# A change to a kernel

A Trainium2 kernel in Tile. Each change is traced through the code before it is run; then its result is given, and at the end why.

## The inputs

From the reference program:

~~~python
D_MODEL = 1024
BATCH = 1
SEQ = 128
DEPTH = 1
DEC_BATCH = 1
DEC_SEQ = 2048
PAST_LEN = 128
GRID_W = 64
EPS = 1e-6
A_WIDTH = D_MODEL // 2
A_HEADS = 4
A_DV = A_WIDTH // A_HEADS
A_KWIDTH = A_WIDTH // 2
A_DK = A_KWIDTH // A_HEADS
A_RANK = 16
A_TAU = 16.0
A_CHUNK = 64
B_WIDTH = D_MODEL // 4
B_KSIZE = 31
C_WIDTH = D_MODEL // 4
C_HEADS = 4
C_HEAD_DIM = C_WIDTH // C_HEADS
C_CHUNK = 128
MIX_WIDTH = A_WIDTH + B_WIDTH + C_WIDTH
D_FF = 4 * D_MODEL
N_MOD = 6
IN_SPLITS = (
    A_KWIDTH,
    2 * A_KWIDTH,
    2 * A_KWIDTH + A_WIDTH,
    2 * A_KWIDTH + 2 * A_WIDTH,
    2 * A_KWIDTH + 2 * A_WIDTH + 2 * A_RANK,
    2 * A_KWIDTH + 2 * A_WIDTH + 2 * A_RANK + 2 * B_WIDTH,
)
IN_WIDTH = 2 * A_KWIDTH + 2 * A_WIDTH + 2 * A_RANK + 2 * B_WIDTH + 2 * C_WIDTH
kernel_name = "hybrid_gla_conformer_gmlp_diffusion_step"
_drawn_inputs = setup_inputs
def setup_inputs(seed: int = 0) -> dict:
    key = jax.random.key(seed)
    ks = jax.random.split(key, 32)
    f32 = jnp.float32
    L = DEPTH
    def nrm(k, shape, scale):
        return jax.random.normal(k, shape, f32) * scale
    return {
        "x_prompt": nrm(ks[0], (BATCH, SEQ, D_MODEL), 1.0),
        "x_sample": nrm(ks[1], (DEC_BATCH, DEC_SEQ, D_MODEL), 1.0),
        "c": nrm(ks[2], (DEC_BATCH, D_MODEL), 1.0),
        "state_gla": nrm(ks[3], (DEC_BATCH, DEPTH, 2, A_HEADS, A_DK, A_DV), 1.0),
        "c_ctx": nrm(ks[4], (D_MODEL,), 1.0),
        "w_mod": nrm(ks[5], (L, D_MODEL, N_MOD * D_MODEL), 0.5 * D_MODEL ** -0.5),
        "b_mod": nrm(ks[6], (L, N_MOD * D_MODEL), 0.05),
        "norm1_g": 1.0 + nrm(ks[7], (L, D_MODEL), 0.05),
        "w_in": nrm(ks[8], (L, D_MODEL, IN_WIDTH), D_MODEL ** -0.5),
        "w_a_gate": nrm(ks[9], (L, 2, A_RANK, A_KWIDTH), A_RANK ** -0.5),
        "b_a_gate": nrm(ks[10], (L, 2, A_KWIDTH), 0.5),
        "a_norm_g": 1.0 + nrm(ks[11], (L, A_DV), 0.05),
        "w_dw": nrm(ks[12], (L, B_KSIZE, 1, B_WIDTH), B_KSIZE ** -0.5),
        "b_ln_g": 1.0 + nrm(ks[13], (L, B_WIDTH), 0.05),
        "b_ln_b": nrm(ks[14], (L, B_WIDTH), 0.05),
        "c_ln_g": 1.0 + nrm(ks[15], (L, C_WIDTH), 0.05),
        "c_ln_b": nrm(ks[16], (L, C_WIDTH), 0.05),
        "w_s": nrm(ks[17], (L, C_HEADS, C_CHUNK, C_CHUNK), C_CHUNK ** -0.5),
        "b_s": 1.0 + nrm(ks[18], (L, C_HEADS, C_CHUNK), 0.1),
        "w_out": nrm(ks[19], (L, MIX_WIDTH, D_MODEL), MIX_WIDTH ** -0.5),
        "norm2_g": 1.0 + nrm(ks[20], (L, D_MODEL), 0.05),
        "w_ff1": nrm(ks[21], (L, D_MODEL, D_FF), D_MODEL ** -0.5),
        "w_ff2": nrm(ks[22], (L, D_FF, D_MODEL), D_FF ** -0.5),
        "final_g": 1.0 + nrm(ks[23], (D_MODEL,), 0.05),
    }
def setup_inputs(seed=0):
    import zlib
    import numpy as np
    out = dict(_drawn_inputs(seed))
    spreads = {}
    factors = {'state_gla': 8.0,
     'a_norm_g': 6.779,
     'b_ln_g': 8.0,
     'b_ln_b': 8.0,
     'c_ln_g': 8.0,
     'c_ln_b': 8.0,
     'b_s': 5.139,
     'norm2_g': 4.658}
    for name, (base, spread) in spreads.items():
        noise = np.random.default_rng([zlib.crc32(name.encode()), seed]).standard_normal(out[name].shape)
        drawn = base * np.exp(spread * noise) if base else spread * noise
        out[name] = __import__('jax').numpy.asarray(drawn.astype(out[name].dtype))
    for name, factor in factors.items():
        out[name] = (out[name] * factor).astype(out[name].dtype)
    return out
~~~

## The kernel

This version passes the check below. Parts that the changes do not touch are left out, as marked.

~~~python
from contextlib import ExitStack
import concourse.bass as bass
import concourse.tile as tile
from concourse import mybir
from concourse.masks import make_identity
from concourse._compat import with_exitstack
F32 = mybir.dt.float32
F32R = mybir.dt.float32r
U32 = mybir.dt.uint32
AF = mybir.ActivationFunctionType
ALU = mybir.AluOpType
AX = mybir.AxisListType
PSUM = bass.MemoryType.PSUM
DRAM = bass.MemoryType.DRAM
P = 128
D = 1024
KD = D // P
NT = 17
NTOK = NT * P
H = 4
# ... lines 21 to 26 left out
DFF = 4096
# ... lines 28 to 37 left out
def tile_hybrid(
# ... lines 39 to 42 left out
    w_s, b_s, w_out, norm2_g, w_ff1, w_ff2, final_g,
    y_prompt, y_sample, new_state,
):
    nc = tc.nc
    V, S, G, T = nc.vector, nc.scalar, nc.gpsimd, nc.tensor
    ld = nc.sync
    st = nc.gpsimd
    def x_rows(t):
        return x_prompt[0] if t == 0 else x_sample[0, (t - 1) * P:t * P, :]
    def y_rows(t):
        return y_prompt[0] if t == 0 else y_sample[0, (t - 1) * P:t * P, :]
    def act(out, in_, func, scale=1.0, bias=0.0, **kw):
        return S.activation(out=out, in_=in_, func=func, scale=scale, bias=bias, **kw)
    def stt(out, in0, scalar, in1, op0, op1):
        return V.scalar_tensor_tensor(out=out, in0=in0, scalar=scalar, in1=in1, op0=op0, op1=op1)
    dram = ctx.enter_context(tc.tile_pool(name="dram", bufs=1, space=DRAM))
    hT_d = [dram.tile([P, 2, D], F32R, name=f"hT_d{t}") for t in range(NT)]
    qd_d = [dram.tile([P, 512], F32, name=f"qd_d{t}") for t in range(NT)]
    oi_d = [dram.tile([P, 512], F32, name=f"oi_d{t}") for t in range(NT)]
    ss_d = [dram.tile([P, 512], F32, name=f"ss_d{n}") for n in range(2 * NT)]
    mix_d = [dram.tile([P, KD, P], F32, name=f"mix_d{t}") for t in range(NT)]
    x1_d = [dram.tile([P, D], F32, name=f"x1_d{t}") for t in range(NT)]
    gate_d = dram.tile([2, 2, KD, P], F32, name="gate_d")
# ... lines 66 to 72 stand in the diff
    dec = const.tile([P, NT, H, 2], F32, name="dec")
    mhalf = const.tile([P, H], F32, name="mhalf")
    V.memset(mhalf, -0.5)
    modc = const.tile([P, 32, 2], F32, name="modc")
    cols = const.tile([P, NCOL], F32, name="cols")
    bm, blg, blb, clg, g2, ang = (cols[:, a:b] for a, b in ((0, 48), (56, 58), (58, 60), (60, 62), (62, 70), (70, 71)))
    rawp = ctx.enter_context(tc.tile_pool(name="rawp", bufs=1))
    psp = ctx.enter_context(tc.tile_pool(name="psp", bufs=4, space=PSUM))
    xps = ctx.enter_context(ExitStack())
    xpp = xps.enter_context(tc.tile_pool(name="xpp", bufs=1))
    wps = ctx.enter_context(ExitStack())
    wp = wps.enter_context(tc.tile_pool(name="wp", bufs=1))
    hbs = ctx.enter_context(ExitStack())
    hb = hbs.enter_context(tc.tile_pool(name="hb", bufs=2, side="right"))
    def raw():
        return rawp.tile([P, D], F32, tag="raw", name="raw", bufs=3)
    def xp_tile():
        return xpp.tile([P, 1536], F32, tag="xp", name="xp", bufs=3)
    def cacc():
        return rawp.tile([P, D], F32, tag="cacc", name="cacc", bufs=2)
    def wtile(dt=F32R):
        return wp.tile([P, D], dt, tag="w", name="w", bufs=23)
    def hunit():
        return hb.tile([P, 2, D], F32R, name="hb"), hb.tile([P, D], F32, name="hc")
    def zbank():
        return psp.tile([P, 512], F32, tag="z", name="z", bufs=4)
    def gbank():
        return psp.tile([P, 512], F32, tag="g", name="g", bufs=4)
    def mm(out, lhsT, rhs, start=True, stop=True, read=False):
        tc.keep_in_program_order(T.matmul(out, lhsT, rhs, start=start, stop=stop, skip_group_check=read))
    def tr(out, in_, idn=None):
        tc.keep_in_program_order(T.transpose(out, in_, ident if idn is None else idn))
    def ld_in_order(out, in_):
        tc.keep_in_program_order(ld.dma_start(out=out, in_=in_))
    def mm_units(cols, lhs, rhs, done, bank=zbank):
        box = []
        def unit(k):
            if k == 0:
                box.append(bank())
            lh, ll = lhs(k)
            rh, rl = rhs(k)
            mm3(box[0][:, 0:cols], lh, ll, rh, rl, k == 0, k == KD - 1)
            if k == KD - 1:
                done(box[0])
        return [lambda k=k: unit(k) for k in range(KD)]
    def weave(units, items):
        items = sorted(items, key=lambda it: it[0])
        for i, u in enumerate(units):
            while items and items[0][0] <= i:
                items.pop(0)[1]()
            u()
        for _, f in items:
            f()
    def rstd_of(out, ss, n, eps=EPS):
        V.tensor_scalar(out, ss, 1.0 / n, eps, op0=ALU.mult, op1=ALU.add)
        G.tensor_tensor(out=out, in0=out, in1=mhalf[:, 0:out.shape[-1]], op=ALU.pow)
    def gelu2(out, ps, tmp):
        act(tmp, ps, AF.Square)
        stt(tmp, tmp, GELU_A, ps, ALU.add, ALU.mult)
        act(tmp, tmp, AF.Tanh, scale=GELU_S)
        stt(out, tmp, 1.0, ps, ALU.add, ALU.mult)
    def split(hi, lo, src, order=lambda inst: None):
        order(S.copy(out=hi, in_=src))
        order(V.tensor_tensor(out=lo, in0=src, in1=hi.bitcast(F32), op=ALU.subtract))
    def mm3(ps, lh, ll, rh, rl, first, last, read=False):
        mm(ps, lh, rh, first, False, read)
        mm(ps, lh, rl, False, False, read)
        mm(ps, ll, rh, False, last, read)
    def load_pair(w, k0, c0, hi, lo):
        rw = raw()
        ld.dma_start(out=rw.rearrange("p (k n) -> p k n", k=2),
                     in_=w[0, k0 * P:(k0 + 2) * P, c0:c0 + 512].rearrange("(k p) n -> p k n", p=P))
        split(hi, lo, rw)
    def pairs(w, c0, last=None):
        out = []
        def step(kp):
            hi = wtile()
            lo = last() if last is not None and kp == KD // 2 - 1 else wtile()
            load_pair(w, 2 * kp, c0, hi, lo)
            out.append((hi, lo))
        return out, [lambda kp=kp: step(kp) for kp in range(KD // 2)]
    def of_pairs(prs):
        def rhs(k):
            cs_ = slice(k % 2 * 512, (k % 2 + 1) * 512)
            return prs[k // 2][0][:, cs_], prs[k // 2][1][:, cs_]
        return rhs
    def of_unit(hu, a=0):
        def lhs(k):
            ks = slice(k * P, (k + 1) * P)
            return hu[:, a, ks], hu[:, a + 1, ks]
        return lhs
    with ExitStack() as p1:
        cp = p1.enter_context(tc.tile_pool(name="cp1", bufs=1))
        sb = p1.enter_context(tc.tile_pool(name="sb1", bufs=2))
        cs = cp.tile([16, P], F32, name="cs")
        ld_in_order(out=cs[0:8], in_=c_ctx.rearrange("(k p) -> k p", p=P))
        ld_in_order(out=cs[8:16], in_=c[0].rearrange("(k p) -> k p", p=P))
        sg0 = cp.tile([16, P], F32, name="sg0")
        first = S.activation(out=sg0, in_=cs, func=AF.Tanh, scale=0.5)
        with tc.issue_after(first.ins):
            S.preload_act_table_set("natural_log_exp_and_others")
        V.tensor_scalar(sg0, sg0, 0.5, 0.5, op0=ALU.mult, op1=ALU.add)
        V.tensor_tensor(out=sg0, in0=sg0, in1=cs, op=ALU.mult)
        pc = gbank()
# ... lines 177 to 179 left out
        V.tensor_copy(out=sc[:, :, 0:2], in_=pc[:, 0:16].rearrange("p (c k) -> p k c", c=2))
        def prep_load(t, buf, tmp):
            xn = buf()[:, 0:D]
            (ld_in_order if t < 3 else ld.dma_start)(out=xn, in_=x_rows(t))
            ssq = sb.tile([P, 1], F32, name="ssq", bufs=4)
            act(tmp()[:, 0:D], xn, AF.Square, accum_out=ssq)
            rstd_of(ssq, ssq, D)
            V.tensor_scalar(xn, xn, ssq, None, op0=ALU.mult)
# ... lines 188 to 190 left out
        def prep_half(xn, hu, cd, half):
            pt = gbank()
            hu, hf = hu
            for kk in range(4):
                k = half * 4 + kk
                tr(pt[:, kk * P:(kk + 1) * P], xn[:, k * P:(k + 1) * P])
            for kk in range(4):
                k = half * 4 + kk
                o_, i_ = hf[:, k * P:(k + 1) * P], pt[:, kk * P:(kk + 1) * P]
                act(o_, i_, AF.Identity, scale=s1[:, k, cd:cd + 1], bias=sh1[:, k, cd:cd + 1])
            ks = slice(half * 512, (half + 1) * 512)
            split(hu[:, 0, ks], hu[:, 1, ks], hf[:, ks])
        def prep_start(q):
            pt = gbank()
# ... lines 205 to 209 left out
            def finish(t):
                hu, hf = hus[t]
                for kk in range(2):
                    k = 2 * q + kk
                    o_, i_ = hf[:, k * P:(k + 1) * P], pt[:, (2 * t + kk) * P:(2 * t + kk + 1) * P]
                    if kk:
                        r = V.tensor_scalar(o_, i_, s1[:, k, t:t + 1], sh1[:, k, t:t + 1], op0=ALU.mult, op1=ALU.add)
                    else:
                        r = act(o_, i_, AF.Identity, scale=s1[:, k, t:t + 1], bias=sh1[:, k, t:t + 1])
                    tc.keep_in_program_order(r)
                ks = slice(q * 256, (q + 1) * 256)
                split(hu[:, 0, ks], hu[:, 1, ks], hf[:, ks], tc.keep_in_program_order)
                if q % 2:
                    ks = slice(q // 2 * 512, (q // 2 + 1) * 512)
                    st.dma_start(out=hT_d[t][:, :, ks], in_=hu[:, :, ks])
            return finish
        def prep(t, xn):
            hu = hunit()
            def half(kh):
                prep_half(xn, hu, 0 if t == 0 else 1, kh)
                if kh == 1 and t < NT - 2:
                    st.dma_start(out=hT_d[t], in_=hu[0])
            return hu, [lambda: half(0), lambda: half(1)]
# ... lines 233 to 236 left out
        def load_w1(k):
            rw = xp_tile()
            ld_in_order(out=rw[:, 0:768], in_=w_in[0, k * P:(k + 1) * P, 0:768])
            ld_in_order(out=rw[:, 784:1040], in_=w_in[0, k * P:(k + 1) * P, 768:1024])
            for i, o in ((0, 768), (1, 1040)):
                G.tensor_copy(out=rw[:, o:o + 16], in_=rlr[:, k, i * 16:(i + 1) * 16])
            if k % 2 == 0:
                qkw.append((wtile(), wtile()))
            for i in range(4 * k, 4 * k + 4):
                if i % 3 == 0:
                    vw.append(wtile())
            def halves():
                for i in range(2):
                    split(v_piece(4 * k + 2 * i), v_piece(4 * k + 2 * i + 1), rw[:, 512 + i * 272:784 + i * 272],
                          tc.keep_in_program_order)
                qs = slice(k % 2 * 512, (k % 2 + 1) * 512)
                split(qkw[k // 2][0][:, qs], qkw[k // 2][1][:, qs], rw[:, 0:512], tc.keep_in_program_order)
# ... lines 254 to 261 left out
        def mod1(q):
# ... lines 263 to 271 left out
            def step(ks=range(KD)):
# ... lines 273 to 378 left out
        def gla1(t, banks=[zbank] * 3):
# ... lines 380 to 391 left out
            def qk_done(pz):
                qk = w["qk"] = sb.tile([P, 2, H, 2, DK], F32, name="qk", bufs=1)
                for a in (1, 0):
                    src = pz[:, a * 256:(a + 1) * 256].rearrange("p (h k) -> p h k", h=H).unsqueeze(2) \
# ... lines 396 to 400 left out
            units = (mm_units(272, lhs, v_rhs(0), v_done(0), banks[0]) + mm_units(272, lhs, v_rhs(1), v_done(1), banks[1])
# ... lines 402 to 469 left out
            def increments():
                pd = w["pd"] = [gbank() for _ in range(2)]
                for h in range(H):
                    hs = slice(h * P, (h + 1) * P)
# ... lines 474 to 478 left out
            def state(cc):
# ... lines 480 to 483 left out
                for h in range(H):
                    hs = slice(h * P, (h + 1) * P)
# ... lines 486 to 492 left out
                if n == 1:
                    for h in range(H):
                        hs = slice(h * P, (h + 1) * P)
# ... lines 496 to 522 left out
        units, early, late = gla1(0)
# ... lines 524 to 545 left out
        ld_in_order(out=rlr, in_=w_in[0, :, C_LR:C_LR + 32].rearrange("(k p) n -> p k n", p=P))
# ... lines 547 to 568 left out
        for t in range(1, NT):
            items = late
            if t == 1:
                units = units1[2 * KD:]
                items = list(zip((0, 3, 4.5), early + late[:1]))
                early = list(zip((1, 4), early1))
                late = (list(zip((1, 3, 5, 7, 10), late[1:])) + list(zip((5, 8, 15, 12, 17, 17), late1)))
            else:
                units, early, late = gla1(t)
                early = list(zip((16.5, 20), early))
            if t + 1 < NT:
                hus[t + 1], steps = prep(t + 1, xns[t + 1])
                items = items + list(zip((4, 6) if t == 1 else (3, 10.5), steps))
            if t + 2 < NT:
                xns[t + 2] = prep_load(t + 2, xp_tile, xp_tile)
            items = items + early
# ... lines 585 to 602 left out
        banks = []
        lhs = of_unit(hus[NT - 1][0])
        units = mm_units(512, lhs, of_pairs(gw), banks.append) + mm_units(512, lhs, of_pairs(uvw), banks.append)
# ... lines 606 to 608 left out
    for half in range(2):
# ... lines 610 to 616 left out
    def tunit(dt=F32R):
        return tp[0].tile([P, D], dt, tag="T", name="T", bufs=18)
    def gate_row(dst, g, cd):
        ld.dma_start(out=dst, in_=gate_d[g, cd:cd + 1].rearrange("o k p -> o (k p)").broadcast_to([P, D]))
# ... lines 621 to 629 left out
        ld_in_order(out=mt, in_=mix_d[t].rearrange("p k t -> p (k t)"))
        x1 = wtile(F32)
        ld_in_order(out=x1, in_=x_rows(t))
# ... lines 633 to 639 left out
    def out_proj(t):
# ... lines 641 to 645 left out
        tmp = raw() if t == 0 else wtile(F32) if t == NT - 1 else tunit(F32)
        def done(half):
            def f(pz):
                fs = slice(half * 512, (half + 1) * 512)
                V.tensor_tensor(out=tmp[:, fs], in0=pz, in1=g1rows[cd][:, fs], op=ALU.mult)
                V.tensor_tensor(out=x1[:, fs], in0=tmp[:, fs], in1=x1[:, fs], op=ALU.add)
                if half == 1:
                    st.dma_start(out=x1_d[t], in_=x1)
                    ssq = const.tile([P, 1], F32, name="ssq3", bufs=2)
# ... lines 655 to 661 left out
        units = []
        for half in range(2):
            units += mm_units(512, lhs, of_pairs(wo[half]), done(half))
        hs = []
# ... lines 666 to 691 left out
        V.tensor_tensor(out=cb[0][:, 1], in0=b12, in1=b11, op=ALU.subtract)
        V.tensor_tensor(out=cb[0][:, 0], in0=b22, in1=cb[0][:, 1], op=ALU.subtract)
        V.tensor_tensor(out=cb[1][:, 0], in0=b22, in1=b12, op=ALU.subtract)
        V.tensor_tensor(out=cb[1][:, 1], in0=b21, in1=cb[0][:, 0], op=ALU.subtract)
        st.dma_start(out=dst[:, 5, :, js], in_=b22)
        st.dma_start(out=dst[:, 2:4, :, js], in_=cb[0])
# ... lines 698 to 701 left out
    with ExitStack() as p2:
# ... lines 703 to 705 left out
        ld.dma_start(out=bsr, in_=b_s[0:1])
# ... lines 707 to 721 left out
        def mixing_const():
            pt = gbank()
            for h in range(H):
                o_ = pt[(h % 2) * 64:(h % 2 + 1) * 64, (h // 2) * P:(h // 2 + 1) * P]
# ... lines 726 to 736 left out
        class Conv:
# ... lines 738 to 746 left out
            def put(self, t, src):
                r = self.tiles.index(t) * P // self.rw
                n = P // self.rw
                for ct in range(2):
                    S.copy(out=self.xp[:, ct, r:r + n, PAD:PAD + self.rw],
                           in_=src[:, ct * P:(ct + 1) * P].rearrange("p (r w) -> p r w", r=n))
            def steps(self):
                nt = len(self.tiles) * P
                def tap(ct, w):
                    if ct == 0 and w == 0:
                        self.acc = cacc().rearrange("p (c n) -> p c n", c=2)
                    o_ = self.acc[:, ct, 0:nt].rearrange("p (r w) -> p r w", r=self.nr)
# ... lines 759 to 764 left out
                def norm(j):
                    js = slice(j * P, (j + 1) * P)
                    pc = gbank()
                    for ct in range(2):
                        tr(pc[:, ct * P:(ct + 1) * P], self.acc[:, ct, js])
                    tmp = raw()
                    yb = tmp[:, 0:256]
                    normalize(yb, pc[:, 0:256], EPS)
                    self.tmp[j] = tmp
                def silu(j):
                    t = self.tiles[j]
                    tmp = self.tmp[j]
# ... lines 777 to 791 left out
        class ConvQueue:
            def __init__(self):
                self.groups, self.due, self.slot, self.credit = [], [], 0, 0.0
            def add(self, conv):
                taps, norms = conv.steps()
                self.groups.append((conv.tiles, taps, norms))
            def tick(self, rate):
# ... lines 799 to 802 left out
                while self.groups:
                    tiles, taps, norms = self.groups[0]
# ... lines 805 to 824 left out
        def attn2(t):
# ... lines 826 to 828 left out
            else:
                hu = hunit()
                st.dma_start(out=hu[0], in_=hT_d[t])
            w = {}
            sg = sb2.tile([P, 512], F32, name="sg")
            def g_done(pz):
                act(sg, pz, AF.Tanh, scale=0.5)
                stt(sg, sg, 1.0, pz, ALU.add, ALU.mult)
# ... lines 837 to 840 left out
            def glu_done(pz):
                ag = w["ag"] = sb2.tile([P, 256], F32, name="ag")
                act(ag, pz[:, 256:512], AF.Tanh, scale=0.5)
                stt(ag, ag, 1.0, pz[:, 0:256], ALU.add, ALU.mult)
            qd = hu[1][:, 0:512].rearrange("p (h t) -> p h t", h=H)
            ld.dma_start(out=hu[1][:, 0:512], in_=qd_d[t])
            oi = hu[1][:, 512:1024]
            ld.dma_start(out=oi, in_=oi_d[t])
            rs = {}
            for cc in (1, 0):
                rs[cc] = sb2.tile([P, 512], F32, name="r", bufs=4)
                ld.dma_start(out=rs[cc], in_=ss_d[2 * t + cc])
            def scan(cc):
# ... lines 854 to 856 left out
                if t > 0:
                    if r_next is not None:
                        tn, cn = (n + 1) // 2, (n + 1) % 2
                        f = sb2.tile([P, H, P], F32, name="fs", bufs=1)[64:128]
                        G.tensor_tensor(out=f, in0=r_next[64:128].rearrange("p (h v) -> p h v", h=H),
                                        in1=dec[64:128, tn, :, cn:cn + 1].broadcast_to([64, H, P]), op=ALU.mult)
                        G.tensor_tensor(out=r[64:128].rearrange("p (h v) -> p h v", h=H), in0=f,
                                        in1=r[64:128].rearrange("p (h v) -> p h v", h=H), op=ALU.add)
# ... lines 865 to 868 left out
            def o_norm():
                po = gbank()
                for h in range(H):
                    hs = slice(h * P, (h + 1) * P)
                    for cc in range(2):
                        cs_ = slice(cc * CH, (cc + 1) * CH)
                        mm(po[cs_, hs], qd[:, h, cs_], rs[cc][:, hs])
                V.tensor_tensor(out=oi, in0=oi, in1=po, op=ALU.add)
                osq = sb2.tile([P, 512], F32, name="osq")
                s4 = sb2.tile([P, H], F32, name="s4")
                for h in range(H):
                    hs = slice(h * P, (h + 1) * P)
                    act(osq[:, hs], oi[:, hs], AF.Square, accum_out=s4[:, h:h + 1])
                rstd_of(s4, s4, DV)
                for h in range(H):
                    hs = slice(h * P, (h + 1) * P)
                    S.mul(osq[:, hs], oi[:, hs], s4[:, h:h + 1])
                w["on"] = osq
            def o_gate():
                V.tensor_tensor(out=oi, in0=w["on"], in1=sg, op=ALU.mult)
            def o_t():
                pt = gbank()
# ... lines 891 to 893 left out
                S.mul(oa, pt, ang[:, 0:1])
                st.dma_start(out=mix_d[t][:, 0:4, :], in_=oa.rearrange("p (h t) -> p h t", h=H))
            def gate():
                uv = w["uv"]
                pg = gbank()
                for h in range(H):
                    mm(pg[(h % 2) * 64:(h % 2 + 1) * 64, (h // 2) * P:(h // 2 + 1) * P],
                       uv[:, 256 + h * 64:256 + (h + 1) * 64], wsT[:, h, :])
                pu = gbank()
                for ct in range(2):
                    tr(pu[:, ct * P:(ct + 1) * P], uv[:, ct * P:(ct + 1) * P])
                oc = sb2.tile([P, 2, P], F32, name="oc")
                for ct in range(2):
                    stt(oc[:, ct, :], pg[:, ct * P:(ct + 1) * P], clg[:, ct:ct + 1], tcn[:, ct, :],
                        ALU.mult, ALU.add)
                V.tensor_tensor(out=oc, in0=oc, in1=pu[:, 0:256].rearrange("p (c n) -> p c n", c=2), op=ALU.mult)
                st.dma_start(out=mix_d[t][:, 6:8, :], in_=oc)
            def conv_in():
                nonlocal conv
                if conv is None or t not in conv.tiles:
                    conv = Conv([g for g in cgroups if t in g][0])
                pt = gbank()
                for ct in range(2):
                    tr(pt[:, ct * P:(ct + 1) * P], w["ag"][:, ct * P:(ct + 1) * P])
                conv.put(t, pt)
                if t == conv.tiles[0]:
                    cq.add(conv)
            return hu, [g_done, uv_done, glu_done], [scans, o_norm, o_gate, o_t], [gate, conv_in]
        def ticks(n, rate):
            return [(p_ + 0.5, lambda: cq.tick(rate / n)) for p_ in range(n)]
        stt(s2, modc[:, 2 * KD:3 * KD, :], 1.0, g2.unsqueeze(2).broadcast_to([P, KD, 2]), ALU.add, ALU.mult)
        glw, gl_steps = pairs(w_in, C_GLU, lambda: cp2.tile([P, D], F32R, name="wlast"))
        weights = [gw, uvw, glw]
        late = []
        for t in range(NT - 1, -1, -1):
            hu, done, early, late2 = attn2(t)
            lhs = of_unit(hu[0])
            if t == NT - 1:
                early[0]()
                for f, pz in zip(done, banks):
# ... lines 934 to 938 left out
                late = list(zip((0, 0.5, 1.5, 6.5, 5.0, 7, 13, 8.5), (mixing, tap_columns, early[1], mixing_const, early[2],
                                                            *late2, early[3])))
            else:
                units = sum([mm_units(512, lhs, of_pairs(w_), d_) for w_, d_ in zip(weights, done)], [])
                items = late + list(zip((7, 12.5, 17, 21) if t == NT - 2 else (0, 5.5, 13.5, 29), early)) + ticks(24, RATE2)
                if t == 0:
                    items += zip((8.5, 10.5, 13, 17.5, 17, 18.5, 20, 21.5), wo_steps)
                weave(units, items)
                late = list(zip((8, 6), late2))
        stage(NT - 1)
        staged[NT - 1, 0]()
        units, late3 = out_proj(NT - 1)
        weave(units, late + ticks(16, RATE3) + stages(NT - 2))
    hbs.close()
    tp.append(tps.enter_context(tc.tile_pool(name="tp", bufs=1, side="right", reuse_waits="tile")))
    hc = []
    TB = [{}, {}]
    def split_in_place(hi, lo, eng=V):
        S.copy(out=hi, in_=lo.bitcast(F32))
        eng.tensor_tensor(out=lo, in0=lo.bitcast(F32), in1=hi.bitcast(F32), op=ALU.subtract)
    def right_operand(g, i, kk, dst):
        unit = tunit if i < 4 else uunit
        hi, lo = unit(), unit()
        st.dma_start(out=lo.bitcast(F32).rearrange("p (k n) -> p k n", k=2), in_=tb_d[g][:, i, 2 * kk:2 * kk + 2])
        split_in_place(hi, lo, G if kk else V)
        dst[i, kk] = (hi, lo)
    for t in range(NT - 2, -1, -1):
        units, nxt_late = out_proj(t)
        if t == 0:
            hc += [tunit().rearrange("p (k t) -> p k t", k=KD) for _ in range(2)]
        items = late3 + ticks(16, RATE3) + stages(t - 1)
        if t in (3, 1):
            items += [(10 + 4 * kk, lambda kk=kk, i=(3 - t) // 2: right_operand(0, i, kk, TB[0])) for kk in range(2)]
        weave(units, items)
# ... lines 973 to 978 left out
    def uunit(dt=F32R):
        return fp.tile([P, D], dt, tag="u", name="u", bufs=12)
    def wunit(dt=F32R):
        return fp.tile([P, D], dt, tag="v", name="v", bufs=11)
    NP = DFF // 256
    def left_operand(i):
        w, rw, sf = {}, {}, {}
        def load(r):
            rw[r] = raw()
            ld.dma_start(out=rw[r].rearrange("p (k n) -> p k n", k=4),
                         in_=w_ff1[0, r * 512:(r + 1) * 512, i * 256:(i + 1) * 256].rearrange("(k p) n -> p k n", p=P))
        def plain(r):
            hi, lo = wunit(), wunit()
            split(hi, lo, rw[r])
            w[r] = [x.rearrange("p (k f n) -> p k f n", k=4, f=2) for x in (hi, lo)]
        def sums(r):
            a1, a2 = (rw[x].rearrange("p (k f n) -> p k f n", k=4, f=2) for x in range(2))
            sf[r] = cacc()
            s_ = sf[r].rearrange("p (k f n) -> p k f n", k=4, f=2)
            if r == 0:
                V.tensor_tensor(out=s_[:, :, 0], in0=a1[:, :, 1], in1=a2[:, :, 1], op=ALU.add)
                V.tensor_tensor(out=s_[:, :, 1], in0=s_[:, :, 0], in1=a1[:, :, 0], op=ALU.subtract)
            else:
                s2_ = sf[0].rearrange("p (k f n) -> p k f n", k=4, f=2)[:, :, 1]
                V.tensor_tensor(out=s_[:, :, 0], in0=a1[:, :, 0], in1=a1[:, :, 1], op=ALU.subtract)
                V.tensor_tensor(out=s_[:, :, 1], in0=a2[:, :, 0], in1=s2_, op=ALU.subtract)
        def mixed(r):
            hi, lo = wunit(), wunit()
            split(hi, lo, sf[r])
            w[2 + r] = [x.rearrange("p (k f n) -> p k f n", k=4, f=2) for x in (hi, lo)]
        return w, [lambda: load(0), lambda: load(1), lambda: plain(0), lambda: plain(1),
                   lambda: sums(0), lambda: mixed(0), lambda: sums(1), lambda: mixed(1)]
    LEFT = ((0, 0), (1, 0), (2, 1), (2, 0), (3, 0), (3, 1), (1, 1))
    def ff1_units(g, i, w, tb):
        za, zc, gb = zbank(), zbank(), gbank()
# ... lines 1014 to 1020 stand in the diff
            stt(x, x, 0.0, x, ALU.max, ALU.mult)
        def comb(out, a, b, op):
            G.tensor_tensor(out=out, in0=a, in1=b, op=op)
        def after(p):
            if p == 0:
                S.copy(out=f00, in_=za)
            elif p == 1:
                V.tensor_tensor(out=f00, in0=f00, in1=gb, op=ALU.add)
                square(f00)
# ... lines 1030 to 1045 stand in the diff
                V.tensor_tensor(out=f10, in0=f10, in1=f10, op=ALU.mult)
                comb(fz[:, 1], f10, fy[:, 0], ALU.subtract)
                st.dma_start(out=dst[:, 0:2], in_=fx)
                st.dma_start(out=dst[:, 4:7], in_=fz)
        def unit(p, k):
            r, f = LEFT[p]
            th, tl = tb[p, k // 2]
            ks = slice(k % 2 * 512, (k % 2 + 1) * 512)
            mm3(bank[p], w[r][0][:, k, f], w[r][1][:, k, f], th[:, ks], tl[:, ks],
                k == 0 and p in (0, 1, 3), k == 3, p != 1)
            if k == 3:
                after(p)
        return [lambda p=p, k=k: unit(p, k) for p in range(7) for k in range(4)]
    def ff1_context(i, w):
        box = []
        def unit(k):
            if k == 0:
                box.append(gbank())
            hi, lo = (x[:, k % 4].rearrange("p f n -> p (f n)") for x in w[k // 4])
            mm3(box[0][:, 0:256], hc[0][:, k], hc[1][:, k], hi, lo, k == 0, k == KD - 1)
            if k == KD - 1:
                box.append(const.tile([P, 256], F32, name="fci", bufs=1))
                S.copy(out=box[1], in_=box[0][:, 0:256])
        def turn():
            pt = gbank()
            for f in range(2):
                tr(pt[:, f * P:(f + 1) * P], box[1][:, f * P:(f + 1) * P])
            fo = const.tile([P, 256], F32, name="fco", bufs=2)
            act(fo, pt[:, 0:256], AF.Relu)
            V.tensor_tensor(out=fo, in0=fo, in1=fo, op=ALU.mult)
            st.dma_start(out=fc_d[i // 2][:, i % 2], in_=fo.rearrange("p (f n) -> p f n", f=2))
        return [lambda k=k: unit(k) for k in range(KD)], turn
    ORDER = [(i, kk) for i in range(7) for kk in range(2)]
    w, steps = left_operand(0)
    steps[0]()
    steps[1]()
    steps[2]()
    for i, kk in ORDER[4:6]:
        right_operand(0, i, kk, TB[0])
    for f in steps[3:6]:
        f()
    for i, kk in ORDER[6:8]:
        right_operand(0, i, kk, TB[0])
    for f in steps[6:]:
        f()
# ... lines 1091 to 1111 stand in the diff
            items = []
            if g == 0:
                more, nxt_turn = ff1_context(i, w)
                units = units + more
                if turn is not None:
                    items.append((5, turn))
                turn = nxt_turn
            elif i == 0:
                items.append((5, turn))
            if (g, i) == (0, 0):
                items += [(12, late3[0][1]), (20, late3[1][1])]
# ... lines 1123 to 1130 stand in the diff
    fps.close()
    gp = ctx.enter_context(tc.tile_pool(name="gp", bufs=1, reuse_waits="tile"))
    CP = 2
    NC_ = NP // CP
    ya, yl, norms, ctr = {}, {}, [], [0]
    def ounit(dt=F32R):
# ... lines 1137 to 1157 stand in the diff
        g, ts = b // 2, slice(b % 2 * 256, b % 2 * 256 + 256)
        ps = slice(2 * n, min(2 * n + 2, 7))
        s = f_d[c][g][:, ps, :, ts].rearrange("p a q n -> p (a q) n")
        x = operand(s, ounit if n < 3 else sunit)
        for a in range(s.shape[1]):
            out[2 * n + a // 2, a % 2] = [y[:, a * 256:a * 256 + 256] for y in x]
    def fc_operand(c, out):
        x = operand(fc_d[c].rearrange("p q f n -> p (q f) n"), sunit)
        for q in range(2):
            for f in range(2):
# ... lines 1168 to 1246 stand in the diff
            mm3(bank, lh, ll, *w2[p, q], q == 0 and p in (0, 1, 3), q == CP - 1, p != 1)
# ... lines 1248 to 1307 stand in the diff
        'w_s', 'b_s', 'w_out', 'norm2_g', 'w_ff1', 'w_ff2', 'final_g']
_OUTS = [((1, 128, 1024), 'float32'), ((1, 2048, 1024), 'float32'), ((1, 1, 2, 4, 64, 128), 'float32')]
def kernel(**inputs):
    import numpy as _np
    import concourse.bacc as _bacc
    import concourse.tile as _tile
    from concourse import mybir as _mybir
    from concourse.bass_utils import run_bass_kernel_spmd as _run
    nc = _bacc.Bacc("TRN2", target_bir_lowering=False, num_devices=1)
    arrays, args = {}, []
    for name in _INS:
        a = _np.ascontiguousarray(inputs[name])
        arrays[f"in_{name}_dram"] = a
        args.append(nc.dram_tensor(f"in_{name}_dram", a.shape, _mybir.dt.from_np(a.dtype), kind="ExternalInput").ap())
    for i, (shape, dtype) in enumerate(_OUTS):
        dt = _mybir.dt.from_np(_np.dtype(dtype))
        args.append(nc.dram_tensor(f"out_{i}_dram", shape, dt, kind="ExternalOutput").ap())
    with _tile.TileContext(nc) as tc:
        tile_hybrid(tc, *args)
    r = _run(nc, [arrays], core_ids=[0])
    return tuple(r.results[0][f"out_{i}_dram"] for i in range(len(_OUTS)))
~~~

## The check

Each version is built for the chip and then run in the instruction-level simulator with its race detector on. The run must end, and the outputs must be finite and agree with the reference within bounds. A version can fail by a data race, a semaphore race, a deadlock, NaN or inf, wrong values, a read of memory that it has not written, or a refusal by the build. The simulator fills memory that was never written with NaN and refuses most reads of bytes that still belong to an earlier tile. Tile gives a tile its slot at its first write; tiles of one tag take their slots in the order in which the code first writes them, while other ready work may be reordered; a deadlock over slots is found when the kernel is built. The race detector takes semaphore waits and drains, with what follows from them, as order. Queue order serves between TensorE's matmuls and transposes, except in the row-tile case below; on another engine it does not order a compute instruction's write after an earlier compute instruction's read, whatever the distance. It also counts as data races, when nothing orders them, two engines on one PSUM bank and 32-partition quadrant, reads included; two matmuls from different row tiles of one tiling mode into one bank and quadrant; and two Pool instructions in which different Q7 cores both read or both write the same 16 partitions, the cores being counted from each operand's start partition. A wait on an engine's compute instruction covers its earlier compute instructions. Most reads of SBUF or PSUM bytes last written under another tensor's name are refused, padding included.

## Change 1, to the kernel above

~~~diff
--- before.py
+++ after.py
@@ -66,7 +66,7 @@
     tb_d = [dram.tile([P, 7, 4, 512], F32, name=f"tb_d{g}") for g in range(2)]
     f_d = [[dram.tile([P, 7, 2, 512], F32, name=f"f_d{c}_{g}") for g in range(2)] for c in range(DFF // 512)]
     fc_d = [dram.tile([P, 2, 2, P], F32, name=f"fc_d{c}") for c in range(DFF // 512)]
-    w2_d = [dram.tile([P, 2, 2, D], F32, name=f"w2_d{c}") for c in range(DFF // 512)]
+    w2_d = [dram.tile([P, 2, 7, 512], F32, name=f"w2_d{c}") for c in range(DFF // 512)]
     const = ctx.enter_context(tc.tile_pool(name="const", bufs=1))
     ident = const.tile([P, P], F32, name="ident")
     make_identity(nc, ident)
@@ -1014,7 +1014,7 @@
         fx = xf.tile([P, 2, 512], F32, tag="fx", name="fx", bufs=2)
         fy = xf.tile([P, 2, 512], F32, tag="fy", name="fy", bufs=1)
         fz = xf.tile([P, 3, 512], F32, tag="fz", name="fz", bufs=1)
-        f00, f10, f01, f11 = fx[:, 0], fx[:, 1], fz[:, 0], fz[:, 2]
+        f00, f10, f01, f11 = fx[:, 0], fx[:, 1], fy[:, 1], fz[:, 2]
         bank = (za, gb, za, zc, za, zc, za)
         dst = f_d[i // 2][g][:, :, i % 2]
         def square(x):
@@ -1030,16 +1030,16 @@
             elif p == 2:
                 S.copy(out=f01, in_=za)
             elif p == 3:
-                S.copy(out=f11, in_=zc)
+                S.copy(out=fy[:, 0], in_=zc)
             elif p == 4:
-                V.tensor_tensor(out=f11, in0=f11, in1=za, op=ALU.add)
+                V.tensor_tensor(out=f11, in0=fy[:, 0], in1=za, op=ALU.add)
                 square(f11)
             elif p == 5:
                 V.tensor_tensor(out=f01, in0=f01, in1=zc, op=ALU.add)
                 square(f01)
+                comb(fz[:, 0], f00, f01, ALU.subtract)
                 comb(fy[:, 1], f01, f11, ALU.add)
                 comb(fy[:, 0], fy[:, 1], f00, ALU.subtract)
-                comb(fz[:, 0], f00, f01, ALU.subtract)
                 st.dma_start(out=dst[:, 2:4], in_=fy)
             else:
                 act(f10, za, AF.Relu)
@@ -1091,21 +1091,28 @@
     for i, kk in ORDER[8:]:
         right_operand(0, i, kk, TB[0])
     turn = None
-    def w2_prep(i, unit):
+    def w2_prep(i, unit, g2):
         box = []
+        d_ = w2_d[i // 2][:, i % 2]
         def load():
             for f in range(2):
                 box.append(unit())
-                ld.dma_start(out=box[f], in_=w_ff2[0, (2 * i + f) * P:(2 * i + f + 1) * P, :])
+                ld_in_order(out=box[f], in_=w_ff2[0, (2 * i + f) * P:(2 * i + f + 1) * P, :])
+        def gate():
+            for x in box:
+                G.tensor_tensor(out=x, in0=x, in1=g2, op=ALU.mult)
+            st.dma_start(out=d_[:, 0], in_=box[0][:, 0:512])
+            for f, p in ((0, 1), (1, 5)):
+                st.dma_start(out=d_[:, p], in_=box[1][:, f * 512:f * 512 + 512])
         def step():
             (x, y), (z, w) = ((b[:, 0:512], b[:, 512:]) for b in box)
-            G.tensor_tensor(out=w, in0=w, in1=y, op=ALU.subtract)
-            G.tensor_tensor(out=y, in0=y, in1=x, op=ALU.subtract)
-            G.tensor_tensor(out=x, in0=w, in1=x, op=ALU.add)
+            G.tensor_tensor(out=y, in0=w, in1=y, op=ALU.subtract)
+            G.tensor_tensor(out=x, in0=y, in1=x, op=ALU.add)
+            G.tensor_tensor(out=w, in0=w, in1=x, op=ALU.subtract)
             G.tensor_tensor(out=z, in0=z, in1=x, op=ALU.subtract)
-            for f in range(2):
-                st.dma_start(out=w2_d[i // 2][:, i % 2, f], in_=box[f])
-        return load, step
+            for p, o in ((2, x), (4, y), (3, w), (6, z)):
+                st.dma_start(out=d_[:, p], in_=o)
+        return load, gate, step
     for g in range(2):
         for i in range(NP):
             units = ff1_units(g, i, w, TB[g])
@@ -1123,8 +1130,11 @@
             if (g, i) != (1, NP - 1):
                 w, steps = left_operand((i + 1) % NP)
                 items += zip((0, 0.5, 5.5, 10.5, 13.5, 17.5, 18.5, 25.5), steps)
+            if g == 1 and i == 3:
+                g2f = raw()
+                gate_row(g2f, 1, 1)
             if g == 1 and i in (4, 8):
-                items += zip((3, 12), w2_prep(i // 4 - 1, lambda: tunit(F32)))
+                items += zip((3, 10, 22), w2_prep(i // 4 - 1, lambda: tunit(F32), g2f))
             if (g, i) == (0, NP - 1):
                 items += [(4 * p + 4.5 + kk, lambda p=p, kk=kk: right_operand(1, p, kk, TB[1])) for p, kk in ORDER]
             weave(units, items)
@@ -1137,21 +1147,18 @@
         return gp.tile([P, D], dt, tag="o", name="o", bufs=24)
     def sunit(dt=F32R):
         return gp.tile([P, 512], dt, tag="s", name="s", bufs=6)
-    def operand(src, unit, via=None):
+    def split_two(hi, lo, src):
+        ctr[0] += 1
+        S.copy(out=hi, in_=src)
+        (G if ctr[0] % 2 else V).tensor_tensor(out=lo, in0=src, in1=hi.bitcast(F32), op=ALU.subtract)
+    def operand(src, unit):
         hi, lo = unit(), unit()
-        lv = lo.bitcast(F32) if via is None else via()
+        lv = lo.bitcast(F32)
         ld_in_order(out=lv.rearrange("p (a n) -> p a n", a=src.shape[1]), in_=src)
-        ctr[0] += 1
-        S.copy(out=hi, in_=lv)
-        (G if ctr[0] % 2 else V).tensor_tensor(out=lo, in0=lv, in1=hi.bitcast(F32), op=ALU.subtract)
+        split_two(hi, lo, lv)
         return hi, lo
     def w2_operand(c, p, out):
-        if p in (0, 1, 5):
-            s = w_ff2[0, CP * c * 256:CP * (c + 1) * 256, 512 * (p == 5):512 * (p == 5) + 512]                 .rearrange("(q f p) n -> f p q n", f=2, p=P)[int(p in (1, 5))]
-        else:
-            row, half = {2: (0, 0), 3: (0, 1), 4: (1, 1), 6: (1, 0)}[p]
-            s = w2_d[c][:, :, row, 512 * half:512 * half + 512]
-        x = operand(s, ounit, raw if p in (0, 1, 5) else None)
+        x = operand(w2_d[c][:, :, p], ounit)
         for q in range(CP):
             out[p, q] = [y[:, q * 512:(q + 1) * 512] for y in x]
     def f_operand(c, b, n, out):
@@ -1168,79 +1175,50 @@
                 out[f, q] = [y[:, (2 * q + f) * P:(2 * q + f + 1) * P] for y in x]
     fgr = cacc()
     ld.dma_start(out=fgr, in_=final_g.unsqueeze(0).broadcast_to([P, D]))
-    g2rows = {1: cacc()}
-    gate_row(g2rows[1], 1, 1)
-    def put(c, t, hs, bank, first):
-        last = c == NC_ - 1
-        if last:
-            if t not in yl:
-                yl[t] = ounit(F32)
-            o_ = yl[t][:, hs]
-        else:
-            if t not in ya:
-                ya[t] = tunit(F32)
-            o_ = ya[t][:, hs]
-        if first and (last or c == 0):
-            S.copy(out=o_, in_=bank)
-        else:
-            V.tensor_tensor(out=o_, in0=o_, in1=bank, op=ALU.add)
-    xs = {}
-    def whole(c, t, h, eng=G):
-        fs = slice(h * 512, (h + 1) * 512)
-        y = ya[t]
-        if c == NC_ - 2:
-            if t not in xs:
-                xs[t] = raw()
-                ld_in_order(out=xs[t], in_=x1_d[t])
-            V.tensor_tensor(out=y[:, fs], in0=y[:, fs], in1=g2rows[min(t, 1)][:, fs], op=ALU.mult)
-            eng.tensor_tensor(out=y[:, fs], in0=xs[t][:, fs], in1=y[:, fs], op=ALU.add)
-        elif c == NC_ - 1:
-            tmp = yl[t][:, fs]
-            if (t, 0) not in xs:
-                xs[t, 0] = const.tile([P, 2], F32, name="ssq4", bufs=6)
-            ssq = xs[t, 0]
-            V.tensor_tensor(out=tmp, in0=tmp, in1=g2rows[min(t, 1)][:, fs], op=ALU.mult)
-            eng.tensor_tensor(out=y[:, fs], in0=y[:, fs], in1=tmp, op=ALU.add)
-            act(tmp, y[:, fs], AF.Square, accum_out=ssq[:, h:h + 1])
+    g2r = cacc()
+    gate_row(g2r, 1, 1)
+    left, right = slice(0, 512), slice(512, 1024)
+    def tiles_of(b):
+        return [NT - 1 - 8 * (b // 2) - 4 * (b % 2) - 2 * j for j in range(2)]
+    def residual(b):
+        for t in sum([[e, e - 1] for e in tiles_of(b)], []):
+            ya[t] = tunit(F32)
+            ld_in_order(out=ya[t], in_=x1_d[t])
+    def square(t, h):
+        if (t, 0) not in yl:
+            yl[t] = const.tile([P, 2], F32, name="ssq4", bufs=8)
+        fs = (left, right)[h]
+        act(raw4[0][:, fs], ya[t][:, fs], AF.Square, accum_out=yl[t][:, h:h + 1])
     def norm(t):
-        y, ssq = ya[t], xs[t, 0]
+        y, ssq = ya[t], yl[t]
         V.tensor_tensor(out=ssq[:, 0:1], in0=ssq[:, 0:1], in1=ssq[:, 1:2], op=ALU.add)
         rstd_of(ssq[:, 0:1], ssq[:, 0:1], D)
-        for i in range(2):
-            fs = slice(i * 512, (i + 1) * 512)
+        for fs in (left, right):
             stt(y[:, fs], y[:, fs], ssq[:, 0:1], fgr[:, fs], ALU.mult, ALU.mult)
             ld.dma_start(out=y_rows(t)[:, fs], in_=y[:, fs])
-    left, right = slice(0, 512), slice(512, 1024)
     def ff2_units(c, b, F, w2):
-        units = []
         banks = {}
-        tt = [NT - 1 - 8 * (b // 2) - 4 * (b % 2) - 2 * j for j in range(2)]
+        tt = tiles_of(b)
+        last = c == NC_ - 1
         def after(p, j):
             za, zc, gb = banks[j]
             e, o = tt[j], tt[j] - 1
             bank = (za, gb, za, zc, za, zc, za)[p]
-            t, hs, first = ((e, left, 1), (e, left, 0), (e, right, 1), (o, right, 1), (o, right, 0),
-                            (e, right, 0), (o, left, 1))[p]
-            put(c, t, hs, bank, first)
-            if p == 1:
-                whole(c, e, 0)
-            elif p == 4:
-                whole(c, o, 1)
-            elif p == 5:
-                whole(c, e, 1)
-            elif p == 6:
-                whole(c, o, 0)
-            if c == NC_ - 1 and p in (1, 2, 3, 4) and norms:
+            t, h = ((e, 0), (e, 0), (e, 1), (o, 1), (o, 1), (e, 1), (o, 0))[p]
+            y = ya[t][:, (left, right)[h]]
+            V.tensor_tensor(out=y, in0=y, in1=bank, op=ALU.add)
+            if last and p in (1, 4, 5, 6):
+                square(t, h)
+            if last and norms and (p < 5 or b == 3):
                 norm(norms.pop(0))
-            if c == NC_ - 1 and p in (5, 6):
-                norms.append(e if p == 5 else o)
+            if last and p in (5, 6):
+                norms.append(t)
         def unit(p, j, q):
-            if p == 0 and q == 0:
-                banks[j] = [zbank(), None, None]
-            if p == 1 and q == 0:
-                banks[j][2] = gbank()
-            if p == 3 and q == 0:
-                banks[j][1] = gbank()
+            if q == 0:
+                if p == 0:
+                    banks[j] = [zbank(), None, None]
+                elif p in (1, 3):
+                    banks[j][3 - (p + 1) // 2] = gbank()
             za, zc, gb = banks[j]
             bank = (za, gb, za, zc, za, zc, za)[p]
             lh, ll = (x[:, j * P:(j + 1) * P] for x in F[p, q])
@@ -1248,60 +1226,70 @@
             if q == CP - 1:
                 after(p, j)
         return [lambda p=p, j=j, q=q: unit(p, j, q) for p in range(7) for j in range(2) for q in range(CP)]
-    def ff2_context(c, F, w2):
+    yc = [zbank(), zbank()]
+    def context(c, b, Fc):
         box = []
-        def unit(n, q):
-            if n == 0 and q == 0:
-                box.extend([zbank(), gbank()])
-            bank = box[n == 1]
-            mm3(bank, *F[n % 2, q], *w2[(0, 1, 3, 5)[n], q], q == 0 and n < 2, q == CP - 1, n != 1)
-            if q < CP - 1 or n == 2:
-                return
-            put(c, 0, right if n == 3 else left, bank, n != 1)
-            if n:
-                whole(c, 0, n // 2, V)
-        return [lambda n=n, q=q: unit(n, q) for n in range(4) for q in range(CP)]
-    w2, F = {}, {}
+        def load():
+            rw = raw()
+            k = 2 * CP * c + b
+            ld_in_order(out=rw, in_=w_ff2[0, k * P:(k + 1) * P, :])
+            box.extend([ounit(), ounit()])
+            split_two(*box, rw)
+        def unit(h):
+            hs = (left, right)[h]
+            mm3(yc[h], *Fc[b % 2, b // 2], box[0][:, hs], box[1][:, hs], c + b == 0, (c, b) == (NC_ - 1, 3), True)
+            if (c, b) == (NC_ - 1, 3):
+                tmp = yl[0, 1]
+                V.tensor_tensor(out=tmp[:, hs], in0=yc[h], in1=tmp[:, hs], op=ALU.mult)
+                V.tensor_tensor(out=ya[0][:, hs], in0=ya[0][:, hs], in1=tmp[:, hs], op=ALU.add)
+                square(0, h)
+                if h:
+                    norms.append(0)
+        return load, [lambda: unit(0), lambda: unit(1)]
+    w2, F, Fc = {}, {}, {}
     for n, p in ((0, 0), (None, 1), (1, 2), (None, 3), (2, 4), (None, 5), (3, 6)):
         if n is not None:
             f_operand(0, 0, n, F)
         w2_operand(0, p, w2)
+        if p == 0:
+            residual(0)
+    fc_operand(0, Fc)
+    raw4 = []
     for c in range(NC_):
-        w2n, F0 = {}, {}
-        if c == NC_ - 2:
-            g2rows[0] = tunit(F32)
-            gate_row(g2rows[0], 1, 0)
+        w2n, F0, Fcn = {}, {}, {}
         more = c + 1 < NC_
-        for b in range(5):
+        if not more:
+            raw4.append(raw())
+            ya[0], yl[0, 1] = tunit(F32), tunit(F32)
+            ld_in_order(out=ya[0], in_=x1_d[0])
+            gate_row(yl[0, 1], 1, 0)
+        for b in range(4):
             items, Fn = [], {}
-            units = ff2_units(c, b, F, w2) if b < 4 else ff2_context(c, F, w2)
+            units = ff2_units(c, b, F, w2)
+            cload, cunits = context(c, b, Fc)
+            units[16:16] = cunits
+            items.append((3, cload))
             def fl(at, ns, cb, out):
                 return [(x, lambda n=n: f_operand(*cb, n, out)) for x, n in zip(at, ns)]
-            def wl(at, ps):
-                return [(x, lambda p=p: w2_operand(c + 1, p, w2n)) for x, p in zip(at, ps)] if more else []
+            def wl(c_, at, ps, out):
+                return [(x, lambda p=p: w2_operand(c_, p, out)) for x, p in zip(at, ps)]
             if b < 3:
-                items += fl((1, 9, 17, 21), range(4), (c, b + 1), Fn)
-            elif b == 3:
-                items.append((0.5, lambda: fc_operand(c, Fn)))
-                if more:
-                    items += fl((1, 9, 17, 21.5), range(4), (c + 1, 0), F0)
-                items += wl((13, 21), (1, 2))
-            else:
-                items += wl((0.5, 1.5, 3, 5), (4, 6, 3, 5))
-            if b < 2 and more:
-                items += zip((3, 8), w2_prep(CP * (c + 1) + b, raw))
-            if b == 2:
-                items += wl((5,), (0,))
+                items += fl((1, 9, 18.5, 23), range(4), (c, b + 1), Fn)
+            elif more:
+                items += fl((1, 9, 18.5, 23), range(4), (c + 1, 0), F0)
+                items += wl(c + 1, (6, 11, 14, 20, 25), (0, 1, 2, 3, 4), w2n)
+                items.append((26, lambda: fc_operand(c + 1, Fcn)))
+            if b == 0 and c > 0:
+                items += wl(c, (0.5, 5), (5, 6), w2)
+            if c == 0 and b < 3:
+                items.append((8, lambda: residual(b + 1)))
+            if b in (0, 1) and more:
+                items += zip((6, 12, 26), w2_prep(CP * (c + 1) + b, raw, g2r))
             weave(units, items)
-            if b == 4:
-                if c == NC_ - 1:
-                    for t in norms:
-                        norm(t)
-                    norm(0)
-                F = F0
-            else:
-                F = Fn
-        w2 = w2n
+            F = F0 if b == 3 else Fn
+        w2, Fc = w2n, Fcn
+    for t in norms:
+        norm(t)
     tps.close()
 _INS = ['x_prompt', 'x_sample', 'c', 'state_gla', 'c_ctx', 'w_mod', 'b_mod', 'norm1_g', 'w_in',
         'w_a_gate', 'b_a_gate', 'a_norm_g', 'w_dw', 'b_ln_g', 'b_ln_b', 'c_ln_g', 'c_ln_b',
~~~

### Trace

1. The diff, in order.
- `w2_d`: from two gated rows per q to seven planes of 512.
- `ff1_units`: `f01` moves to `fy[:, 1]`; p 3 copies to `fy[:, 0]`; p 4 reads it; the `fz[:, 0]` subtraction moves up.
- `w2_prep`: new `gate`, new arithmetic, seven stored planes; `g2f = raw()`; items (3, 10, 22).
- `operand`/`split_two`: `via` removed; `w2_operand` reads `w2_d` only.
- `put` and `whole` removed; `residual`, `square` and a changed `norm` come in; `ssq4` gets bufs=8.
- `ff2_units`: za in tag z, zc and gb in tag g; sums go straight into `ya`.
- `yc` (two z banks) and `context` replace `ff2_context`; the final loop is rescheduled over tags o (24), s (6), raw (3), T (18).

2. FF1 combination. Does the move of `f01` lose a value? p 2 writes fy1 and p 3 writes fy0. p 4 makes fz2 = fy0 + za and squares it. p 5 completes f01, takes fz0 = f00 − f01, then fy1 = f01 + f11, then fy0 = fy1 − f00. The subtraction precedes the overwrite of fy1, and fy0's copy was consumed at p 4. The last branch still takes `comb(fz[:, 1], f10, fy[:, 0], ...)`. These are the same values as before.

3. W2 planes. Old: w−y, y−x, x' = (w−y)+x, z−x', with planes 2, 3, 4, 6 being x', y−x, w−y, z−x'. New: `out=y` is w−y, `out=x` is y+x = x', `out=w` is w−x' = y−x, and z−x'. The stores `((2, x), (4, y), (3, w), (6, z))` match. Planes 0, 1 and 5 are stored in `gate` from gated x, z and w. The step then overwrites those bytes, a write after read on tracked tiles that Tile waits for. All seven planes are written before `w2_operand` reads them: chunk 0 at g=1 i=4 and 8, chunk c+1 at b 0 and 1, read from b 3.

4. Raw slots. `g2f` lives from i=3 to the gate at i=8, leaving two raws for `left_operand`, whose `load(0)` and `load(1)` need two. Slots come from a free pool, so the long holder does not stop the others. In FF2 the `cload` raw at 3 and two W2 boxes at 6 make three. The boxes are stored at 26 and reused in the next b. In the last chunk W2 preparation is absent, and `raw4` plus one cload raw make two.

5. Tag o. Entering b=0 for c>0: five w2 pairs (10) and three F pairs (6) are 16. Then p 5 makes 18, F n0 makes 20, context makes 22, p 6 makes 24. The next, F n1 at 9, follows the release of old n0 after unit 7. In b=3: 14 + 6, n0 gives 22, context 24; `w2n[0]` at 6 takes the slots of plane 0, done at unit 3. Later ones follow likewise: n1 at 9 after n0 and plane 1, planes 1 and 2 at 11 and 14, n2 at 18.5 after the context. No circular wait appears. Tag s: F n3, next n3 and one Fc pair make 6; `Fcn` at 26 follows the context units 16 and 17. Tag T: 16 residuals plus `ya[0]` and `yl[0, 1]` make 18.

6. PSUM. za0 and za1 are first written at units 0 and 2, and yc0 and yc1 at 16 and 17: four z slots. Later za pairs take the two released ones. In g, `3 - (p + 1) // 2` is 2 for p=1 (gb) and 1 for p=3 (zc), four in all. Does keeping yc open across 32 steps disturb its sums? Each yc fills its own bank and uses start only at `c + b == 0`. The Trainium skill's PSUM page says first_mm clears bits over the bank containing its output, so starts in za, zc and gb leave yc alone. VectorE reads yc only after the last matmul, with one PSUM input.

7. Context indexing: k = 4c + b, with `Fc[b % 2, b // 2]` being f and q, and w_ff2 block 2(2c + q) + f = 4c + b. It agrees. Its gate row is cd 0, kept in `yl[0, 1]`, and unscaled w_ff2 is used.

8. Sum of squares. `square` tests `if (t, 0) not in yl:` and then assigns `yl[t] = const.tile([P, 2], ...)`. Which line puts the key `(t, 0)` into `yl`? The only other printed stores are `ya[0], yl[0, 1] = ...`, whose key is (0, 1). The key `(t, 0)` is never stored, so the test is true on every call.

9. Run for the last chunk, c = NC_ − 1, b=0, tokens e = 16 and 14, o = 15 and 13. p 1: `square(16, 0)` makes tile 1 and writes column 0; `square(14, 0)` makes tile 2. p 4: `square(15, 1)` and `square(13, 1)` make tiles 3 and 4. p 5: `square(16, 1)` finds (16, 0) absent, makes tile 5 and writes only column 1; `yl[16]` is now tile 5, and tile 1 is dropped. p 6: tiles 7 and 8 for 15 and 13 hold only column 0.

10. The reader. `norms` holds 16 after p 5. The same call pops only before it appends, and p 6 of b=0 has `p < 5 or b == 3` false, so `norm(16)` comes in b=1 at p 0. It takes `ssq = yl[16]`, tile 5, and does `in0=ssq[:, 0:1], in1=ssq[:, 1:2]`. Column 0 of tile 5 has no writer: `accum_out=yl[t][:, h:h + 1]` with h=1 wrote column 1 only. Could a released slot supply the value? If tile 5 takes an untouched slot, the bytes were never written. If it takes tile 1's released slot, the bytes belong to an earlier tile and the read is refused. Neither is a legal read. Token 0 and every odd token (column 1 unwritten) meet the same fault.

11. Remaining: eight slots of `ssq4`, where dropped tiles release after their single write, so the extra tiles do not block. `residual` loads precede the additions of each b: b+1 at item 8, and b=0 before the loop.

12. Weighing. Slots, banks and algebra close. The key mismatch in `square` is certain on every schedule: the first `norm` reads a half of its [P, 2] tile that nothing wrote. The unwritten read comes first; NaN through rstd into the output would be its consequence if the read itself were let through. The forecast is a read of unwritten or stale memory.

Verdict before the run: it reads memory that it has not written, or goes out of bounds (chance of passing: 3 in 100).

### Result

The version read memory that it had not written, or went out of bounds.

~~~text
RuntimeError: Attempt to read data for sbuf tensor ssq4_19505 (id: 1970) accessed memory that's uninitialized
~~~

## Trying a fix

Steps 8 to 10 found this fault. The message names tensor `ssq4_19505` (id 1970), read uninitialized: a replacement tile made because `(t, 0)` is never a key of `yl`. The test has to ask for `t`, the key stored and read by `norm`; no other printed test has the slip.

~~~diff
--- before.py
+++ after.py
@@ -1186,5 +1186,5 @@
             ld_in_order(out=ya[t], in_=x1_d[t])
     def square(t, h):
-        if (t, 0) not in yl:
+        if t not in yl:
             yl[t] = const.tile([P, 2], F32, name="ssq4", bufs=8)
         fs = (left, right)[h]
~~~

The second `square` of each token now finds the first one's tile, so both columns are written before `norm` adds them. Key (0, 1) does not hide key 0, so token 0 also gets its tile. At most a few tokens wait for their norm, within the eight `ssq4` slots. The risk is a race or wrong value in the final chunk that the stopped run hid; banks and algebra argue against it. Chance of passing: 88 in 100.

The patched version passed the check.

The run confirms that testing the key under which the tile is stored removes the unwritten read, and nothing that it hid fails the check; the patched version was not run on a chip. The patch cures the fault: both columns of a token's sum now reach one tile. It gives up no part of the change. The printed lines show no other place to mend.

## Why change 1 failed

A create-once cache has to test the key that it stores; otherwise each call makes a new tile, and the reader gets the last one with only part of its columns written. The rule comes from the check, which refuses unwritten bytes. The removed `whole` was safe because test and store agreed: `if (t, 0) not in xs:` and `xs[t, 0] = ...`.

A chip would be harmed too (not run): by the code, half of the row's sum of squares stays in the dropped tile and leftover bytes take its place, so the normalization is wrong.

The trace in hindsight. The forecast was right, by the real cause. Step 8 decided it by asking who stores the key `(t, 0)`; steps 9 and 10 hold.

Step 1 is false in "from two gated rows per q": the old `w2_prep` stored ungated differences, and the gate was applied in `whole` by `g2rows`.

The result settles step 10's alternative: the message says uninitialized, not an earlier tile's bytes. The patched version, differing only in the test, also closes the doubts over slots, banks and W2 planes for the simulator. No step needed a left-out line for the finding.

To carry over. When a change moves a create-once tile cache to another dictionary, check that the key tested is the key stored, and that every column the reader sums was written into the same tile.
